# A change to a kernel

A Trainium2 kernel in raw Bass. Each change is traced through the code before it is run; then its result is given, and at the end why.

## The inputs

From the reference program:

~~~python
D_MODEL = 1024
BATCH = 1
SEQ = 512
DEPTH = 2
DEC_BATCH = 8
DEC_SEQ = 1
PAST_LEN = 4096
PAGE_SIZE = 128
D_MIX = 2 * D_MODEL
CONV_WIDTH = 4
CHUNK = 64
NORM_EPS = 1e-6
SSD_WIDTH = D_MIX // 2
SSD_HEAD_DIM = 64
SSD_HEADS = SSD_WIDTH // SSD_HEAD_DIM
SSD_GROUPS = 2
SSD_HPG = SSD_HEADS // SSD_GROUPS
SSD_STATE = 128
SSD_CONV_DIM = SSD_WIDTH + 2 * SSD_GROUPS * SSD_STATE
RET_WIDTH = D_MIX // 4
RET_HEADS = 4
RET_HEAD_DIM = RET_WIDTH // RET_HEADS
ROPE_BASE = 10000.0
LRU_WIDTH = D_MIX // 4
LRU_BLOCKS = 8
LRU_BLOCK_DIM = LRU_WIDTH // LRU_BLOCKS
LRU_C = 8.0
IN_WIDTH = SSD_WIDTH + SSD_CONV_DIM + SSD_HEADS + 4 * RET_WIDTH + 2 * LRU_WIDTH
PEER_KEYS = 128
PEER_EXPERTS = PEER_KEYS * PEER_KEYS
PEER_HEADS = 8
PEER_TOPK = 16
PEER_QUERY_DIM = 256
PEER_HALF = PEER_QUERY_DIM // 2
PEER_TOKEN_BLOCK = 256
kernel_name = 'hymba_ssd_retnet_rglru_peer_step'
~~~

The reference program's inputs, by name, type and shape:

~~~text
x_prompt: float32 [1, 512, 1024]
x_sample: float32 [8, 1, 1024]
state_ssd: float32 [2, 8, 16, 128, 64]
state_ssd_conv: float32 [2, 8, 3, 1536]
state_ret: float32 [2, 8, 4, 128, 128]
state_lru: float32 [2, 8, 512]
state_lru_conv: float32 [2, 8, 3, 512]
norm1_w: float32 [2, 1024]
w_in: float32 [2, 1024, 5648]
ssd_conv_w: float32 [2, 4, 1536]
ssd_conv_b: float32 [2, 1536]
ssd_dt_bias: float32 [2, 16]
ssd_a_log: float32 [2, 16]
ssd_d: float32 [2, 16]
ssd_norm_w: float32 [2, 1024]
lru_conv_w: float32 [2, 4, 512]
lru_conv_b: float32 [2, 512]
lru_wa: float32 [2, 8, 64, 64]
lru_ba: float32 [2, 512]
lru_wi: float32 [2, 8, 64, 64]
lru_bi: float32 [2, 512]
lru_lambda: float32 [2, 512]
w_out: float32 [2, 2048, 1024]
norm2_w: float32 [2, 1024]
peer_wq: float32 [2, 1024, 2048]
peer_keys: float32 [2, 8, 2, 128, 128]
peer_u: float32 [2, 16384, 1024]
peer_v: float32 [2, 16384, 1024]
final_norm_w: float32 [1024]
~~~

## The kernel

This version passes the check below. Parts that the changes do not touch are left out, as marked.

~~~python
from contextlib import ExitStack
import numpy as np
import concourse.bass as bass
from concourse import mybir
F32 = mybir.dt.float32
U32 = mybir.dt.uint32
ACT = mybir.ActivationFunctionType
ALU = mybir.AluOpType
AX = mybir.AxisListType
DEPTH, D, SEQ, NS = 2, 1024, 512, 8
T = SEQ + NS
HALF = T // 2
PAST = 4096
EPS = 1e-6
KT = D // 128
H_SSD, P_SSD, N_SSD = 16, 64, 128
H_RET, D_RET = 4, 128
KEYS, H_PEER, TOPK = 128, 8, 16
HC = 2 * H_PEER
SLOTS = H_PEER * TOPK
CH = 128
NCH = SEQ // CH
XBC, XR, KV, Q, Z, G, GATE = 0, 12, 16, 24, 28, 36, 40
NT = 44
Y_SSD, Y_RET, MIX = 16, 24, 28
UNITS = NT + 16 + 16
RING = 4
TILES_L = 1 + NT + 8 + 16
TT = T // 5
NBLK = T // TT
UBUF = 6
VBUF = 10
GRP = 2
NG = SLOTS // GRP
EXPERTS = KEYS * KEYS
ND = 4
STEPS = 73
EXP_AT = 76
ROWS_AT = 32
C_N1, C_N2, C_CW, C_CB, C_D, C_NW, C_BA, C_BI, C_LAM, NCOL = 0, 8, 16, 80, 96, 104, 112, 116, 120, 124
K_COS, K_SIN, K_PERM, K_ID, K_MASK, K_DM, K_GAM, K_TE, K_IOTA, K_ONE, K_FW, NCST = np.cumsum(
    [0, T, T, 128, 128, 128, 4 * CH, 4 * CH, 4, 128, 128, 8]).tolist()
CHEAD = 16
GAMMA_CH = [float((1.0 - 2.0 ** (-5 - h)) ** CH) for h in range(H_RET)]
GAMMA = [float(1.0 - 2.0 ** (-5 - h)) for h in range(H_RET)]
SCALE = D_RET ** -0.5
def decoder_step(nc, x, w, wdt, keys, u_tab, v_tab, cols, heads, cbuf, h0, wblk, s_ssd, s_ret, cst,
                 y, o_ssd_p, o_ret_p, o_tail, o_cbuf, o_lru, o_ssd_s, o_ret_s):
    with ExitStack() as ctx:
        def sb(name, shape):
            return ctx.enter_context(nc.sbuf_tensor(name, shape, F32))
        def sem(name):
            return ctx.enter_context(nc.semaphore(name))
# ... lines 54 to 56 left out
        C = sb("C", [128, NCST])
        mask = ctx.enter_context(nc.sbuf_tensor("mask", [128, 2, 128], mybir.dt.bfloat16))
# ... lines 59 to 68 left out
        c8 = sb("c8", [128, 6, 4])
        nA = sb("nA", [H_SSD, 1])
        PN = NT * T
        AN = PN + 11360
        AR = sb("AR", [128, AN])
        P = AR[:, 0:PN].rearrange("p (i t) -> p i t", t=T)
        top = [PN]
        def take(shape):
            n = int(np.prod(shape))
            ap = AR[:, top[0]:top[0] + n]
            top[0] += n
            assert top[0] <= AN, (top[0], AN)
            if len(shape) == 2:
                ap = ap.rearrange("p (a b) -> p a b", b=shape[1])
            if len(shape) == 3:
                ap = ap.rearrange("p (a b c) -> p a b c", b=shape[1], c=shape[2])
            return ap
# ... lines 86 to 98 left out
        S = take((H_SSD, P_SSD))
        Sr = take((H_RET, D_RET))
        top[0] = PN
# ... lines 102 to 106 left out
        top[0] = PN
        RW = H_SSD * P_SSD + H_SSD + H_RET * D_RET
# ... lines 109 to 111 left out
        sr_s_t = [take((H_RET, D_RET)) for _ in range(RING)]
        ab_s = take((H_SSD,))
        sdt = take((H_SSD,))
        rows_kept = take((4, T))
        R_CUM, R_NCUM, R_DT, R_TE = range(4)
        def row(i):
            return (rows_kept[0:H_SSD, i, :] if i < 4 else rows_tmp[0:H_SSD, i - 4, :])
        top[0] = PN + T
        rr, la, lt = (take((4, T)) for _ in range(3))
        top[0] = 0
# ... lines 122 to 132 left out
        pick = take((2, SLOTS))
# ... lines 134 to 140 left out
        dots = take((SLOTS,))
        act_d = take((SLOTS,))
        cf = take((SLOTS,))
        u_buf = [take((D,)) for _ in range(UBUF)]
        v_buf = [take((D,)) for _ in range(VBUF - RING)]
        v_buf += [ring[:, i, :, :].rearrange("p b c -> p (b c)") for i in range(RING)]
        PS = ctx.enter_context(nc.psum_tensor("PS", [128, 8, 512], F32))
        ident, ones = C[:, K_ID:K_ID + 128], C[:, K_ONE:K_ONE + 128]
        iota = C[:, K_IOTA:K_IOTA + 128]
        def halves(bank):
            return PS[:, bank:bank + 2, 0:HALF]
        def two(ap):
            return ap.rearrange("p (h t) -> p h t", h=2)
        def hs(i):
            return slice(i * HALF, (i + 1) * HALF)
# ... lines 156 to 160 left out
        raw, dt_raw = sem("raw"), sem("dt_raw")
        conv, act_x, mixin = sem("conv"), sem("act_x"), sem("mixin")
        rot_p, rot_x = sem("rot_p"), sem("rot_x")
# ... lines 164 to 168 left out
        ck_seg, ck_exp, ck_m = sem("ck_seg"), sem("ck_exp"), sem("ck_m")
        ck_y, ck_yr, ck_ye = sem("ck_y"), sem("ck_yr"), sem("ck_ye")
        ck_st, ck_S, st_p = sem("ck_st"), sem("ck_S"), sem("st_p")
        s_t, s_tk = sem("s_t"), sem("s_tk")
        s_rm, s_bc, s_new = sem("s_rm"), sem("s_bc"), sem("s_new")
        s_y, s_ye = sem("s_y"), sem("s_ye")
        ld_s, st_s = ([sem(f"{n}_s{i}") for i in range(RING)] for n in ("ld", "st"))
# ... lines 176 to 179 left out
        states_out, small_out = sem("states_out"), sem("small_out")
# ... lines 181 to 184 left out
        ld_ur = [sem(f"ld_ur{i}") for i in range(UBUF)]
        ld_vr = [sem(f"ld_vr{i}") for i in range(VBUF)]
        e_dot, e_act, e_cf, e_dg, e_mm = (sem(f"e_{n}") for n in ("dot", "act", "cf", "dg", "mm"))
        y_cp, y_tp, m_acc = sem("y_cp"), sem("y_tp"), sem("m_acc")
        st_y = sem("st_y")
        passed = sem("passed")
        v_seq, a_seq = sem("v_seq"), sem("a_seq")
        def apart(eng):
            eng.sem_inc(passed, 1)
        class Order:
            def __init__(self, eng, s):
                self.eng, self.s, self.n, self.settled = eng, s, 0, 0
            def restart(self):
                assert self.settled == self.n
                apart(self.eng)
                self.eng.sem_clear(self.s)
                self.n = self.settled = 0
            def mark(self, ins):
                ins.then_inc(self.s, 1)
                self.n += 1
            def settle(self):
                self.eng.wait_ge(self.s, self.n)
                self.settled = self.n
            def then(self, ins):
                self.mark(ins)
                self.settle()
        block = ctx.enter_context(nc.Block())
        @block.sync
        def _(sp):
            sp.dma_start(xT[:, :, :], x).then_inc(ld_x, 16)
            sp.dma_start(C[:, :], cst).then_inc(ld_x, 16)
            for s, n in ((w_free, RING), (pj_free, 2)):
                sp.sem_inc(s, n)
            for s in (small_out, states_out, ck_seg, ck_S, ck_ye, ck_st, ck_m, s_new, s_ye, s_bc, act_x, rot_x, *st_s):
                sp.sem_inc(s, 1)
            for l in range(DEPTH):
                def load_unit(g, s):
                    sp.dma_start(ring[:, s, :, :], w[l, g * RING + s]).then_inc(ld_w[s], 16)
                G_IN, G_OUT, freed, tiles = NT // RING, 4, (NT + 16) * l, l * TILES_L + NT + 1
                if l > 0:
                    sp.wait_ge(e_mm, l * NBLK * SLOTS)
                with sp.Fori(0, G_IN) as g:
                    for s in range(RING):
                        sp.wait_ge(w_free, freed + g * RING + s + 1)
                        load_unit(g, s)
                for g in range(G_OUT + 1):
                    for s in range(RING):
                        if g == 0:
                            sp.wait_ge(w_free, freed + NT + s + 1)
                        elif g % 2:
                            sp.wait_ge(w_half, l * KT + (g // 2) * RING + s + 1)
                        else:
                            sp.wait_ge(pj, tiles + (g // 2 - 1) * RING + s + 1)
                        load_unit(G_IN + g, s)
                with sp.Fori(1, 4) as g:
                    for s in range(RING):
                        sp.wait_ge(w_free, freed + NT + g * RING + s + 1)
                        load_unit(g + G_IN + G_OUT, s)
            sp.wait_ge(n_h, KT * (2 * DEPTH + 1))
            sp.dma_start(y, hT[:, :, :]).then_inc(st_y, 16)
            sp.wait_ge(st_y, 16)
        @block.gpsimd
        def _(pool):
            for l in range(DEPTH):
# ... lines 249 to 251 left out
                for dst, src in ((col[:, :], cols[l]), (head[:, :], heads[l]), (cb[:, :, :, :], cbuf[l]),
                                 (lru0[:, :, :], h0[l]), (blk[:, :, :], wblk[l]), (wd[:, :, :], wdt[l])):
                    pool.dma_start(dst, src).then_inc(ld_small, 16)
                pool.wait_ge(act_x, 16 * l + 16 + 1)
                pool.wait_ge(rot_x, 8 * l + 8 + 1)
                pool.wait_ge(dt_r, l + 1)
                apart(pool)
                with pool.Fori(0, NS // RING) as i:
                    for b in range(RING):
                        pool.wait_ge(st_s[b], 32 * (l * (NS // RING) + i) + 1)
                        apart(pool)
                        pool.dma_start(st_s_t[b], s_ssd[l, i * RING + b]).then_inc(ld_s[b], 16)
                        pool.dma_start(sr_s_t[b], s_ret[l, i * RING + b]).then_inc(ld_s[b], 16)
                pool.wait_ge(ck_0, l + 1)
                apart(pool)
                with pool.Fori(0, NCH) as c:
                    pool.wait_ge(ck_seg, 4 * (l * NCH + c) + 1)
                    rows = hT[0:H_SSD, 0:4, 0:SEQ].rearrange("p i (c j) -> p i c j", j=CH)
                    pool.tensor_copy(crow[0:H_SSD, :, :], rows[:, :, c, :]).then_inc(ck_r, 1)
                pool.wait_ge(ck_S, 7 * NCH * (l + 1) + 1)
                apart(pool)
                pool.dma_start(o_ssd_p[l], S.rearrange("p a b -> p (a b)")).then_inc(st_p, 16)
# ... lines 274 to 283 left out
                pool.dma_start(o_lru[l], lruo[:, :, :]).then_inc(st_small, 16)
                pool.wait_ge(x_mid, KT * l + KT)
                apart(pool)
                pool.dma_start(kT, keys[l]).then_inc(ld_keys, 16)
                pool.wait_ge(st_small, 48 * l + 48)
                pool.sem_inc(small_out, 1)
                for t in range(NBLK):
                    n = l * NBLK + t
                    pool.wait_ge(q_idx, n + 1)
                    for s in range(SLOTS):
                        g = n * SLOTS + s
                        row_at = bass.IndirectOffsetOnAxis(idx[t % 2][0:TT, s:s + 1], 0)
                        if g >= UBUF:
                            pool.wait_ge(e_dot, g - UBUF + 1)
                        pool.indirect_dma_start(u_buf[g % UBUF][0:TT], None, u_tab, row_at).then_inc(ld_ur[g % UBUF], 16)
                        if g >= VBUF:
                            pool.wait_ge(e_mm, g - VBUF + 1)
                        if s < RING:
                            pool.wait_ge(w_free, (l + 1) * (NT + 16) + RING)
                        pool.indirect_dma_start(v_buf[g % VBUF][0:TT], None, v_tab, row_at).then_inc(ld_vr[g % VBUF], 16)
            pool.wait_ge(st_p, 32 * DEPTH)
            pool.wait_ge(st_small, 48 * DEPTH)
        @block.tensor
        def _(pe):
            mm = pe.matmul
            def sums(src, bank, done, base):
                for k in range(KT):
                    pe.wait_ge(done, base + k + 1)
                    for h in range(2):
                        last = mm(PS[:, bank + h, 0:HALF], ones, src[:, k, hs(h)], start=(k == 0), stop=(k == KT - 1))
                return last
            def unit(l, g, s, b, k0, k1, src, first=True, final=True, normed=None):
                pe.wait_ge(ld_w[s], (l * (UNITS // RING) + g) * 16 + 16)
                for h in range(2):
                    for k in range(8):
                        if normed is not None and h == 0:
                            pe.wait_ge(n_h, normed + k + 1)
                        last = mm(PS[:, 2 * b + h, 0:HALF], ring[:, s, k, :], src[:, k0 + k, hs(h)],
                                  start=(first and k == 0), stop=(final and k == 7), skip_group_check=True)
                return last
            pe.wait_ge(ld_x, 32)
            for l in range(DEPTH):
                tile0 = l * TILES_L
                sums(hT, 0, n_sq, 2 * l * KT).then_inc(n_ss, 1)
                pe.wait_ge(ld_small, 96 * l + 96)
                pe.wait_ge(pj_free, tile0 + 1)
                for h in range(2):
                    for k in range(KT):
                        if h == 0:
                            pe.wait_ge(n_h, 2 * l * KT + k + 1)
                        last = mm(PS[0:H_SSD, 6 + h, 0:HALF], wd[:, k, :], hT[:, k, hs(h)], start=(k == 0), stop=(k == KT - 1))
                last.then_inc(pj, 1)
                def project(g, s):
                    pe.wait_ge(pj_free, tile0 + g * RING + s + 2)
                    unit(l, g, s, s % 2, 0, 8, hT).then_inc(pj, 1)
                with pe.Fori(0, 7) as g:
                    for s in range(RING):
                        project(g, s)
                for i in range(4):
                    project(7, i)
                    pe.wait_ge(raw, 28 * l + 28)
                    for j, t0 in enumerate((KV, Q)):
                        pe.wait_ge(rot_x, l * 8 + i * 2 + 1)
                        for h in range(2):
                            last = mm(PS[:, 4 + 2 * j + h, 0:HALF], C[:, K_PERM:K_PERM + 128],
                                      P[:, t0 + i, hs(h)], start=True, stop=True)
                        last.then_inc(rot_p, 1)
                pe.wait_ge(act_x, 16 * l + 16 + 1)
                pe.wait_ge(rot_x, 8 * l + 8 + 1)
                pe.wait_ge(dt_r, l + 1)
                for i in range(8):
# ... lines 355 to 427 left out
                    def outputs(q):
                        pe.wait_ge(ck_m, 12 * it + 3 * q + 3 + 1)
                        if q == 0:
                            pe.wait_ge(ck_tok, 4 * it + 3)
                        for r in range(4):
                            h = 4 * q + r
                            p0 = 64 * (h % 2)
                            o = PS[p0:p0 + 64, h // 8, (h // 2 % 4) * CH:(h // 2 % 4 + 1) * CH]
                            mm(o, vdt[:, h, :], dec[:, q % 2, r, :], start=True, stop=False, skip_group_check=True)
                            last = mm(o, S[:, h, :], ec[:, q % 2, r, :], start=False, stop=True, skip_group_check=True)
                        last.then_inc(ck_y, 1)
# ... lines 439 to 492 left out
                def scores(t):
                    n = l * NBLK + t
                    pe.wait_ge(q_sc, n)
                    for j in range(HC):
                        last = mm(PS[0:TT, 4 + j // 4, (j % 4) * KEYS:(j % 4 + 1) * KEYS], qT[:, j, t * TT:(t + 1) * TT], kT[:, j, :],
                                  start=True, stop=True)
                    last.then_inc(q_s, 1)
                def token_rows(t):
                    n = l * NBLK + t
                    if n > 0:
                        pe.wait_ge(x_cp, n)
                    if n > 1:
                        pe.wait_ge(m_acc, 2 * (n - 1))
                    for k in range(KT):
                        last = pe.transpose(PS[0:TT, 2 + k // 4, (k % 4) * 128:(k % 4 + 1) * 128], hT[:, k, t * TT:(t + 1) * TT], ident)
                    last.then_inc(x_tp, 1)
                def feature_rows(t):
                    n = l * NBLK + t
                    pe.wait_ge(y_cp, n + 1)
                    if t < NBLK - 1:
                        pe.wait_ge(x_cp, n + 2)
                    for k in range(KT):
                        last = pe.transpose(PS[:, 2 + k // 4, (k % 4) * TT:(k % 4 + 1) * TT], y_tok[0:TT, k * 128:(k + 1) * 128], C[0:TT, K_ID:K_ID + TT])
                    last.then_inc(y_tp, 1)
# ... lines 517 to 539 left out
        def _(act):
            A = act.activation
            own = Order(act, a_seq)
            def norm(m, ready, base, step):
                for k in range(KT):
                    if base + k * step > 0:
                        act.wait_ge(ready, base + k * step)
                    A(hT[:, k, :], xT[:, k, :], ACT.Square).then_inc(n_sq, 1)
                act.wait_ge(n_ss, m + 1)
                A(two(rs), halves(0), ACT.Sqrt, bias=eps[:, 0:1], scale=1.0 / D).then_inc(n_rt, 1)
            act.wait_ge(ld_x, 32)
            act.wait_ge(dt_q, 1)
            for l in range(DEPTH):
# ... lines 553 to 555 left out
                act.wait_ge(pj, tile0 + 1)
                A(two(dtr[0:H_SSD, :]), PS[0:H_SSD, 6:8, 0:HALF], ACT.Copy).then_inc(dt_raw, 1)
                def take_tile(g, s, func, done):
                    act.wait_ge(pj, tile0 + g * RING + s + 2)
                    own.then(A(two(P[:, g * RING + s, :]), halves(2 * (s % 2)), func))
                    act.sem_inc(pj_free, 1)
                    act.sem_inc(w_free, 1)
                    act.sem_inc(done, 1)
                def activate(g, s, func):
                    act.wait_ge(conv, 16 * l + g * RING + s + 1)
                    A(P[:, g * RING + s, :], cv[:, s % 2, :], func).then_inc(act_x, 1)
                def group_loop(a, b, func, done, post=None, post_func=None):
                    with act.Fori(a, b) as g:
                        own.restart()
                        for s in range(RING):
                            take_tile(g, s, func, done)
                            if post is not None:
                                activate(g - post, s, post_func)
                act.sem_inc(pj_free, 1)
                group_loop(0, 1, ACT.Copy, raw)
# ... lines 576 to 580 left out
                act.wait_ge(dt_q, 2 * l + 3)
                A(row(R_TE)[:, 0:SEQ], row(R_TE)[:, 0:SEQ], ACT.Exp).then_inc(dt_e, 1)
                A(row(R_CUM)[:, SEQ:T], row(4)[:, SEQ:T], ACT.Exp).then_inc(dt_e, 1)
                group_loop(2, 5, ACT.Copy, raw, 2, ACT.Silu)
                group_loop(5, 6, ACT.Copy, raw, 2, ACT.Copy)
                group_loop(6, 7, ACT.Copy, raw)
                group_loop(7, 8, ACT.Silu, mixin)
                with act.Fori(0, NS // RING) as i:
                    own.restart()
                    for s in range(RING):
                        n = l * NS + i * RING + s
                        take_tile(i + 8, s, ACT.Silu, mixin)
                        act.wait_ge(s_y, n + 1)
                        A(P[:, Y_SSD:Y_SSD + 12, bass.ds(i * RING + s + SEQ, 1)], PS[:, 7, H_SSD:H_SSD + 12].unsqueeze(2), ACT.Copy).then_inc(s_ye, 1)
                        act.dma_start(o_ssd_s[l, i * RING + s], st_s_t[s].rearrange("p a b -> p (a b)")).then_inc(st_s[s], 16)
                        act.dma_start(o_ret_s[l, i * RING + s], sr_s_t[s].rearrange("p a b -> p (a b)")).then_inc(st_s[s], 16)
                group_loop(10, 11, ACT.Gelu, mixin)
                act.wait_ge(act_x, 16 * l + 16 + 1)
                apart(act)
                act.wait_ge(rot_x, 8 * l + 8 + 1)
                apart(act)
                with act.Fori(0, NCH) as c:
# ... lines 603 to 668 left out
                def take_scores(t):
                    n = l * NBLK + t
                    act.wait_ge(q_s, n + 1)
                    A(s_sb[0:TT, :, :].rearrange("p a b -> p (a b)"), PS[0:TT, 4:8, :].rearrange("p a b -> p (a b)"), ACT.Copy).then_inc(q_sc, 1)
                def take_tokens(t):
                    n = l * NBLK + t
                    act.wait_ge(x_tp, n + 1)
                    A(hx[t % 2][0:TT, :], PS[0:TT, 2:4, :].rearrange("p a b -> p (a b)"), ACT.Copy).then_inc(x_cp, 1)
                def take_results(t):
                    n = l * NBLK + t
                    act.wait_ge(e_mm, (n + 1) * SLOTS)
                    A(y_tok[0:TT, :], PS[0:TT, 0:2, :].rearrange("p a b -> p (a b)"), ACT.Copy).then_inc(y_cp, 1)
                def gate_exps(t):
                    n = l * NBLK + t
                    act.wait_ge(q_sm, n + 1)
                    A(gate[t % 2][0:TT, :], gate[t % 2][0:TT, :], ACT.Exp).then_inc(q_ex, 1)
                def gelus(t, i):
                    g = (l * NBLK + t) * NG + i
                    act.wait_ge(e_dot, (g + 1) * GRP)
                    A(act_d[0:TT, i * GRP:(i + 1) * GRP], dots[0:TT, i * GRP:(i + 1) * GRP], ACT.Gelu).then_inc(e_act, 1)
                def diagonals(t, i):
                    g = (l * NBLK + t) * NG + i
                    act.wait_ge(e_cf, g + 1)
                    for r in range(GRP):
                        s = i * GRP + r
                        if g * GRP + r >= ND:
                            act.wait_ge(e_mm, g * GRP + r - ND + 1)
                        A(dg[s % ND][0:TT, :], C[0:TT, K_ID:K_ID + TT], ACT.Copy, scale=cf[0:TT, s:s + 1]).then_inc(e_dg, 1)
                take_scores(0)
                take_tokens(0)
                gate_exps(0)
                for t in range(NBLK):
                    if t < NBLK - 1:
                        take_scores(t + 1)
                    if t > 0:
                        take_results(t - 1)
                    gelus(t, 0)
                    for i in range(1, NG):
                        if i == EXP_AT // GRP and t < NBLK - 1:
                            gate_exps(t + 1)
                        gelus(t, i)
                        diagonals(t, i - 1)
                        if i == ROWS_AT // GRP + 2 and t < NBLK - 1:
                            take_tokens(t + 1)
                    diagonals(t, NG - 1)
                take_results(NBLK - 1)
            norm(2 * DEPTH, m_acc, 2 * NBLK * DEPTH, 0)
            for b in range(RING):
                act.wait_ge(st_s[b], 32 * DEPTH * (NS // RING) + 1)
        @block.vector
        def _(dve):
            own = Order(dve, v_seq)
            ts, tt, stt = dve.tensor_scalar, dve.tensor_tensor, dve.scalar_tensor_tensor
            def norm(m, w_col):
                dve.wait_ge(n_rt, m + 1)
                own.then(dve.reciprocal(rs, rs))
                for k in range(KT):
                    stt(hT[:, k, :], xT[:, k, :], w_col[:, k:k + 1], rs, ALU.mult, ALU.mult).then_inc(n_h, 1)
            def log1p_of(e, s, w, acc):
                own.then(ts(s, e, 2.0, None, ALU.add))
                own.then(dve.reciprocal(s, s))
                own.then(tt(s, e, s, ALU.mult))
                own.then(tt(w, s, s, ALU.mult))
                own.then(ts(acc, w, 1.0 / 17, None, ALU.mult))
                for k in (15, 13, 11, 9, 7, 5, 3):
                    own.then(stt(acc, acc, 1.0 / k, w, ALU.add, ALU.mult))
                own.then(stt(acc, acc, 1.0, s, ALU.add, ALU.mult))
# ... lines 736 to 739 left out
            for l in range(DEPTH):
# ... lines 741 to 795 left out
                own.restart()
                dve.wait_ge(raw, 28 * l + 28)
                apart(dve)
                with dve.Fori(0, 4) as i:
                    own.restart()
                    for j, t0 in enumerate((KV, Q)):
                        X = P[:, t0 + i, :]
                        dve.wait_ge(rot_p, 8 * l + i * 2 + j + 1)
                        own.mark(tt(two(rt[:, j, :]), halves(4 + 2 * j), two(C[:, K_SIN:K_SIN + T]), ALU.mult))
                        own.then(tt(X, X, C[:, K_COS:K_COS + T], ALU.mult))
                        tt(X, X, rt[:, j, :], ALU.add).then_inc(rot_x, 1)
                own.restart()
                dve.wait_ge(s_t, l + 1)
                own.mark(dve.tensor_copy(sdt[0:NS, :], PS[0:NS, 7, 0:H_SSD]))
                own.mark(dve.tensor_copy(tk_s[0:NS, D:D + H_SSD], PS[0:NS, 7, H_SSD:2 * H_SSD]))
                own.then(ts(tk_s[0:NS, D + H_SSD:RW], PS[0:NS, 6, :], SCALE, None, ALU.mult))
                own.then(tt(tk_s[0:NS, 0:D].rearrange("p (h q) -> p h q", q=P_SSD), PS[0:NS, 4:6, :].rearrange("p b (h q) -> p (b h) q", q=P_SSD),
                            sdt[0:NS, :].unsqueeze(2).to_broadcast([NS, H_SSD, P_SSD]), ALU.mult))
                with dve.Fori(0, NS // RING) as i:
                    for b in range(RING):
# ... lines 816 to 818 left out
                        s, r = st_s_t[b], sr_s_t[b]
                        dve.wait_ge(s_bc, n + 1)
                        ts(rm_s[0:NS, :], tk_s[0:NS, :], C[0:NS, bass.ds(i * RING + b + K_ID, 1)], None, ALU.mult).then_inc(s_rm, 1)
                        dve.wait_ge(ld_s[b], 32 * (l * (NS // RING) + i + 1))
                        for h in range(H_RET):
                            own.mark(ts(r[:, h, :], r[:, h, :], GAMMA[h], None, ALU.mult))
                        dve.wait_ge(s_bc, n + 1 + 1)
                        own.then(dve.tensor_copy(ab_s, PS[:, 7, 0:H_SSD]))
                        own.then(tt(s, s, ab_s.unsqueeze(2).to_broadcast([128, H_SSD, P_SSD]), ALU.mult))
# ... lines 828 to 844 left out
                with dve.Fori(0, NCH) as c:
# ... lines 846 to 848 left out
                    X = PS[:, 0:2, :].rearrange("p b (h q) -> p (b h) q", q=P_SSD)
# ... lines 850 to 913 left out
                with dve.Fori(0, 2) as g:
                    own.restart()
                    for m in range(RING):
                        dve.wait_ge(pj, tile0 + NT + 1 + g * RING + m + 1)
                        X = two(xT[:, g * RING + m, :])
# ... lines 919 to 924 left out
                R = slice(0, TT)
                grid = [TT, H_PEER, TOPK, TOPK]
                pair = s_top[R].rearrange("p (h c) j -> p h c j", c=2)
                def top_part(vals, rows, out, ids, part):
                    half, what = (0, 0, 0, 1, 1)[part], ("max", "find", "drop", "max", "find")[part]
                    o = slice(8 * half, 8 * half + 8)
                    for i in rows:
                        if what == "max":
                            own.mark(dve.max(out[R, i, o], vals[R, i, :]))
                        elif what == "find":
                            own.mark(dve.max_index(ids[R, i, o], out[R, i, o], vals[R, i, :]))
                        else:
                            own.mark(dve.match_replace(vals[R, i, :], out[R, i, o], vals[R, i, :], -3.0e38))
                def select(side):
                    return i_f[R].rearrange("p (h c) j -> p h c j", c=2)[:, :, side, :].unsqueeze(2).to_broadcast(grid)
                def choose(t, step):
                    n = l * NBLK + t
                    own.settle()
                    if step == 0:
                        dve.wait_ge(q_sc, n + 1)
                    if step < 40:
                        top_part(s_sb, range(2 * (step % 8), 2 * (step % 8) + 2), s_top, i_u, step // 8)
                    elif step == 40:
                        own.mark(dve.tensor_copy(i_f[R], i_u[R]))
                        own.mark(tt(cand[R].rearrange("p h (a b) -> p h a b", b=TOPK), pair[:, :, 0, :].unsqueeze(3).to_broadcast(grid),
                                    pair[:, :, 1, :].unsqueeze(2).to_broadcast(grid), ALU.add))
                    elif step < 61:
                        i = (step - 41) % 4
                        top_part(cand, range(2 * i, 2 * i + 2), c_top, sel, (step - 41) // 4)
                    elif step == 61:
                        sel1 = sel[R].rearrange("p h k -> p (h k)")
                        own.mark(ts(j_u[R, 0, :], sel1, 4, None, ALU.logical_shift_right))
                        own.mark(ts(j_u[R, 1, :], sel1, 15, None, ALU.bitwise_and))
                        tt(gate[t % 2][R].rearrange("p (h k) -> p h k", k=TOPK), c_top[R],
                           c_top[R, :, 0:1].to_broadcast([TT, H_PEER, TOPK]), ALU.subtract).then_inc(q_sm, 1)
                    elif step == 62:
                        own.mark(dve.tensor_copy(j_f[R], j_u[R]))
                    elif step < 69:
                        side, what = (step - 63) // 3, (step - 63) % 3
                        oh4 = oh[R].rearrange("p (h k) j -> p h k j", k=TOPK)
                        if what == 0:
                            own.mark(tt(oh[R], C[R, K_IOTA:K_IOTA + TOPK].unsqueeze(1).to_broadcast([TT, SLOTS, TOPK]),
                                        j_f[R, side, :].unsqueeze(2).to_broadcast([TT, SLOTS, TOPK]), ALU.is_equal))
                        elif what == 1:
                            own.mark(tt(oh4, oh4, select(side), ALU.mult))
                        else:
                            own.mark(dve.tensor_reduce(pick[R, side, :].unsqueeze(2), oh[R], AX.X, ALU.add))
                    elif step == 69:
                        own.mark(ts(pick[R, 0, :], pick[R, 0, :], float(KEYS), float(l * EXPERTS), ALU.mult, ALU.add))
                    elif step == 70:
                        tt(idx[t % 2][R, :], pick[R, 0, :], pick[R, 1, :], ALU.add).then_inc(q_idx, 1)
                        dve.wait_ge(q_ex, n + 1)
                        own.mark(dve.tensor_reduce(gsum[R, 0, :].unsqueeze(2), gate[t % 2][R].rearrange("p (h k) -> p h k", k=TOPK), AX.X, ALU.add))
                    elif step == 71:
                        own.mark(dve.reciprocal(gsum[R, 1, :], gsum[R, 0, :]))
                    elif step == 72:
                        g3 = gate[t % 2][R].rearrange("p (h k) -> p h k", k=TOPK)
                        own.mark(tt(g3, g3, gsum[R, 1, :].unsqueeze(2).to_broadcast([TT, H_PEER, TOPK]), ALU.mult))
                def dot(t, s):
                    g = (l * NBLK + t) * SLOTS + s
                    dve.wait_ge(ld_ur[g % UBUF], 16 * (g // UBUF + 1))
                    u = u_buf[g % UBUF][R, :]
                    dve.tensor_tensor_reduce(u, u, hx[t % 2][R, :], 1.0, 0.0, ALU.mult, ALU.add, dots[R, s:s + 1]).then_inc(e_dot, 1)
                def coefficients(t, i):
                    g = (l * NBLK + t) * NG + i
                    dve.wait_ge(e_act, g + 1)
                    o = slice(i * GRP, (i + 1) * GRP)
                    tt(cf[R, o], act_d[R, o], gate[t % 2][R, o], ALU.mult).then_inc(e_cf, 1)
                def add_results(t):
                    n = l * NBLK + t
                    dve.wait_ge(y_tp, n + 1)
                    for i in range(2):
                        X = xT[:, 4 * i:4 * i + 4, t * TT:(t + 1) * TT]
                        tt(X, X, PS[:, 2 + i, 0:4 * TT].rearrange("p (k c) -> p k c", c=TT), ALU.add).then_inc(m_acc, 1)
                for step in range(STEPS):
                    choose(0, step)
                for t in range(NBLK):
                    own.settle()
                    dve.wait_ge(x_cp, l * NBLK + t + 1)
                    for i in range(NG):
                        for r in range(GRP):
                            dot(t, i * GRP + r)
                        if i > 0:
                            coefficients(t, i - 1)
                        if i == 4 and t > 0:
                            add_results(t - 1)
                        for step in range(max(i - 6, 0) * GRP, max(i - 5, 0) * GRP):
                            if t < NBLK - 1 and step < STEPS:
                                choose(t + 1, step)
                    coefficients(t, NG - 1)
                add_results(NBLK - 1)
                dve.wait_ge(m_acc, 2 * NBLK * (l + 1))
            own.restart()
            norm(2 * DEPTH, C[:, K_FW:K_FW + 8])
def kernel(**inputs):
# ... lines 1020 to 1022 left out
    def feat(a):
        return a.reshape(DEPTH, -1, 128).transpose(0, 2, 1)
    stream = np.concatenate([i["x_prompt"][0], i["x_sample"][:, 0]])
    ins = {"x": stream.reshape(T, KT, 128).transpose(2, 1, 0)}
# ... lines 1027 to 1033 left out
    ins["w"] = np.concatenate([units(w_main), out_units, units(i["peer_wq"])], axis=1)
    ins["wdt"] = cut(2560, 2576).reshape(DEPTH, 8, 128, 16).transpose(0, 2, 1, 3)
    ins["keys"] = i["peer_keys"].reshape(DEPTH, HC, KEYS, 128).transpose(0, 3, 1, 2)
    ins["u_tab"] = i["peer_u"].reshape(DEPTH * EXPERTS, D)
    ins["v_tab"] = i["peer_v"].reshape(DEPTH * EXPERTS, D)
    convw = np.concatenate([i["ssd_conv_w"], i["lru_conv_w"]], axis=2)
    convb = np.concatenate([i["ssd_conv_b"], i["lru_conv_b"]], axis=1)
    ins["cols"] = np.concatenate([
# ... lines 1042 to 1046 left out
    cbuf = np.concatenate([i["state_ssd_conv"], i["state_lru_conv"]], axis=3)
# ... lines 1048 to 1059 left out
    ang = np.tile((inv[:, None] * pos[None, :]).astype(np.float32), (2, 1)).astype(np.float64)
# ... lines 1061 to 1067 left out
    gam = np.tile(np.concatenate([np.exp((np.arange(CH) + 1) * g) for g in lg])[None], (128, 1))
    te = np.stack([np.exp((CH - 1 - np.arange(CH)) * g) * SCALE for g in lg], axis=1)
    cst = np.concatenate([np.cos(ang), np.sin(ang), perm, np.eye(128), mask, dm, gam, te,
                          np.tile(np.arange(128.0)[None], (128, 1)), np.ones((128, 128))], axis=1).astype(np.float32)
# ... lines 1072 to 1075 left out
    nc = _bacc.Bacc("TRN2", target_bir_lowering=False, num_devices=1)
    ins = {n: np.ascontiguousarray(a, dtype=np.float32) for n, a in ins.items()}
    args = {n: nc.dram_tensor(n, a.shape, F32, kind="ExternalInput").ap() for n, a in ins.items()}
    args |= {n: nc.dram_tensor(n, s, F32, kind="ExternalOutput").ap() for n, s in outs.items()}
    decoder_step(nc, **args)
    r = _run(nc, [ins], core_ids=[0]).results[0]
    y = r["y"].transpose(2, 1, 0).reshape(T, D)
# ... lines 1083 to 1093 left out
~~~

## The check

Each version is built for the chip and then run in the instruction-level simulator with its race detector on. The run must end, and the outputs must be finite and agree with the reference within bounds. A version can fail by a data race, a semaphore race, a deadlock, NaN or inf, wrong values, a read of memory that it has not written, or a refusal by the build. The simulator fills memory that was never written with NaN and refuses most reads of bytes that still belong to an earlier tile. The race detector takes semaphore waits and drains, with what follows from them, as order. Queue order serves between TensorE's matmuls and transposes, except in the row-tile case below; on another engine it does not order a compute instruction's write after an earlier compute instruction's read, whatever the distance. It also counts as data races, when nothing orders them, two engines on one PSUM bank and 32-partition quadrant, reads included; two matmuls from different row tiles of one tiling mode into one bank and quadrant; and two Pool instructions in which different Q7 cores both read or both write the same 16 partitions, the cores being counted from each operand's start partition. A wait on an engine's compute instruction covers its earlier compute instructions. Most reads of SBUF or PSUM bytes last written under another tensor's name are refused, padding included.

## Change 1, to the kernel above

~~~diff
--- before.py
+++ after.py
@@ -28,13 +28,16 @@
 TILES_L = 1 + NT + 8 + 16
 TT = T // 5
 NBLK = T // TT
+GRP, NG = 1, KEYS
+NB, BT, EARLY = 1, 1, 1
 UBUF = 6
 VBUF = 10
-GRP = 2
-NG = SLOTS // GRP
+SG = 2
+NSG = SLOTS // SG
 EXPERTS = KEYS * KEYS
 ND = 4
 STEPS = 73
+TURNS = (0, 4, 5, 0), (4, 7, 4, 80)
 EXP_AT = 76
 ROWS_AT = 32
 C_N1, C_N2, C_CW, C_CB, C_D, C_NW, C_BA, C_BI, C_LAM, NCOL = 0, 8, 16, 80, 96, 104, 112, 116, 120, 124
@@ -44,7 +47,7 @@
 GAMMA_CH = [float((1.0 - 2.0 ** (-5 - h)) ** CH) for h in range(H_RET)]
 GAMMA = [float(1.0 - 2.0 ** (-5 - h)) for h in range(H_RET)]
 SCALE = D_RET ** -0.5
-def decoder_step(nc, x, w, wdt, keys, u_tab, v_tab, cols, heads, cbuf, h0, wblk, s_ssd, s_ret, cst,
+def decoder_step(nc, x, w, wdt, keys, u_tab, v_tab, cols, heads, cbuf, h0, wblk, s_ssd, s_ret, cst, gates, early,
                  y, o_ssd_p, o_ret_p, o_tail, o_cbuf, o_lru, o_ssd_s, o_ret_s):
     with ExitStack() as ctx:
         def sb(name, shape):
@@ -69,7 +72,7 @@
         c8 = sb("c8", [128, 6, 4])
         nA = sb("nA", [H_SSD, 1])
         PN = NT * T
-        AN = PN + 11360
+        AN = PN + 11376
         AR = sb("AR", [128, AN])
         P = AR[:, 0:PN].rearrange("p (i t) -> p i t", t=T)
         top = [PN]
@@ -112,7 +115,15 @@
         sr_s_t = [take((H_RET, D_RET)) for _ in range(RING)]
         ab_s = take((H_SSD,))
         sdt = take((H_SSD,))
+        take((16,))
         rows_kept = take((4, T))
+        top[0] = PN + 10 * T
+        r_in = [take((KT, 128)) for _ in range(2)]
+        r_out = [take((D,)) for _ in range(2)]
+        assert top[0] <= PN + 9296
+        u_rows = [nc.dram_tensor(f"u_rows{l}", (EXPERTS, D), F32, kind="Internal").ap() for l in range(DEPTH)]
+        u_tiles = [u.rearrange("(n p) d -> n p d", p=128) for u in u_rows]
+        v_rows = v_tab.rearrange("l i p e d -> (l i p e) d")
         R_CUM, R_NCUM, R_DT, R_TE = range(4)
         def row(i):
             return (rows_kept[0:H_SSD, i, :] if i < 4 else rows_tmp[0:H_SSD, i - 4, :])
@@ -185,6 +196,8 @@
         ld_ur = [sem(f"ld_ur{i}") for i in range(UBUF)]
         ld_vr = [sem(f"ld_vr{i}") for i in range(VBUF)]
         e_dot, e_act, e_cf, e_dg, e_mm = (sem(f"e_{n}") for n in ("dot", "act", "cf", "dg", "mm"))
+        r_ld, r_st = ([sem(f"r_{n}{i}") for i in range(2)] for n in ("ld", "st"))
+        r_tp, r_cp = sem("r_tp"), sem("r_cp")
         y_cp, y_tp, m_acc = sem("y_cp"), sem("y_tp"), sem("m_acc")
         st_y = sem("st_y")
         passed = sem("passed")
@@ -215,7 +228,7 @@
             sp.dma_start(C[:, :], cst).then_inc(ld_x, 16)
             for s, n in ((w_free, RING), (pj_free, 2)):
                 sp.sem_inc(s, n)
-            for s in (small_out, states_out, ck_seg, ck_S, ck_ye, ck_st, ck_m, s_new, s_ye, s_bc, act_x, rot_x, *st_s):
+            for s in (*r_st, small_out, states_out, ck_seg, ck_S, ck_ye, ck_st, ck_m, s_new, s_ye, s_bc, act_x, rot_x, r_cp, r_cp, *st_s):
                 sp.sem_inc(s, 1)
             for l in range(DEPTH):
                 def load_unit(g, s):
@@ -252,6 +265,17 @@
                 for dst, src in ((col[:, :], cols[l]), (head[:, :], heads[l]), (cb[:, :, :, :], cbuf[l]),
                                  (lru0[:, :, :], h0[l]), (blk[:, :, :], wblk[l]), (wd[:, :, :], wdt[l])):
                     pool.dma_start(dst, src).then_inc(ld_small, 16)
+                def load_tile(i, b):
+                    pool.dma_start(r_in[b], u_tab[l, i]).then_inc(r_ld[b], 16)
+                for b in range(2):
+                    load_tile(b, b)
+                with pool.Fori(0, KEYS // 2 - 1) as i:
+                    for b in range(2):
+                        pool.wait_ge(r_tp, l * KEYS + i * 2 + b + 1)
+                        load_tile(i * 2 + b + 2, b)
+                for b in range(2):
+                    pool.wait_ge(r_st[b], 16 * (KEYS // 2) * (l + 1) + 1)
+                    apart(pool)
                 pool.wait_ge(act_x, 16 * l + 16 + 1)
                 pool.wait_ge(rot_x, 8 * l + 8 + 1)
                 pool.wait_ge(dt_r, l + 1)
@@ -295,12 +319,12 @@
                         row_at = bass.IndirectOffsetOnAxis(idx[t % 2][0:TT, s:s + 1], 0)
                         if g >= UBUF:
                             pool.wait_ge(e_dot, g - UBUF + 1)
-                        pool.indirect_dma_start(u_buf[g % UBUF][0:TT], None, u_tab, row_at).then_inc(ld_ur[g % UBUF], 16)
+                        pool.indirect_dma_start(u_buf[g % UBUF][0:TT], None, u_rows[l], row_at).then_inc(ld_ur[g % UBUF], 16)
                         if g >= VBUF:
                             pool.wait_ge(e_mm, g - VBUF + 1)
                         if s < RING:
                             pool.wait_ge(w_free, (l + 1) * (NT + 16) + RING)
-                        pool.indirect_dma_start(v_buf[g % VBUF][0:TT], None, v_tab, row_at).then_inc(ld_vr[g % VBUF], 16)
+                        pool.indirect_dma_start(v_buf[g % VBUF][0:TT], None, v_rows, row_at, l * EXPERTS * D).then_inc(ld_vr[g % VBUF], 16)
             pool.wait_ge(st_p, 32 * DEPTH)
             pool.wait_ge(st_small, 48 * DEPTH)
         @block.tensor
@@ -336,9 +360,21 @@
                 def project(g, s):
                     pe.wait_ge(pj_free, tile0 + g * RING + s + 2)
                     unit(l, g, s, s % 2, 0, 8, hT).then_inc(pj, 1)
-                with pe.Fori(0, 7) as g:
-                    for s in range(RING):
-                        project(g, s)
+                def turn(i, b):
+                    n = l * KEYS + i
+                    pe.wait_ge(r_ld[b], 16 * (l * (KEYS // 2) + 1) + (i - b) * 8)
+                    pe.wait_ge(r_cp, n + 1)
+                    for k in range(KT):
+                        last = pe.transpose(PS[:, 4 + 2 * b + k // 4, (k % 4) * 128:(k % 4 + 1) * 128], r_in[b][:, k, :], ident)
+                    last.then_inc(r_tp, 1)
+                pe.wait_ge(dt_raw, l + 1)
+                for a, z, per, first in TURNS:
+                    with pe.Fori(a, z) as g:
+                        for s in range(RING):
+                            project(g, s)
+                            for r in range(per):
+                                turn((g - a) * (RING * per) + (first + s * per + r), (s * per + r) % 2)
+                pe.wait_ge(r_cp, KEYS * (l + 1) + 2)
                 for i in range(4):
                     project(7, i)
                     pe.wait_ge(raw, 28 * l + 28)
@@ -564,11 +600,22 @@
                 def activate(g, s, func):
                     act.wait_ge(conv, 16 * l + g * RING + s + 1)
                     A(P[:, g * RING + s, :], cv[:, s % 2, :], func).then_inc(act_x, 1)
+                def take_turned(i, b):
+                    n = l * KEYS + i
+                    act.wait_ge(r_tp, n + 1)
+                    act.wait_ge(r_st[b], 16 * l * (KEYS // 2) + (i - b) * 8 + 1)
+                    A(r_out[b], PS[:, 4 + 2 * b:6 + 2 * b, :].rearrange("p a b -> p (a b)"), ACT.Copy).then_inc(r_cp, 1)
+                    act.wait_ge(r_cp, n + 1 + 2)
+                    act.dma_start(u_tiles[l][i], r_out[b]).then_inc(r_st[b], 16)
                 def group_loop(a, b, func, done, post=None, post_func=None):
                     with act.Fori(a, b) as g:
                         own.restart()
                         for s in range(RING):
                             take_tile(g, s, func, done)
+                            if b <= 7:
+                                first, per = (0, 5) if b <= 4 else (80 - 64, 4)
+                                for r in range(per):
+                                    take_turned(g * (RING * per) + (first + s * per + r), (s * per + r) % 2)
                             if post is not None:
                                 activate(g - post, s, post_func)
                 act.sem_inc(pj_free, 1)
@@ -581,7 +628,8 @@
                 act.wait_ge(dt_q, 2 * l + 3)
                 A(row(R_TE)[:, 0:SEQ], row(R_TE)[:, 0:SEQ], ACT.Exp).then_inc(dt_e, 1)
                 A(row(R_CUM)[:, SEQ:T], row(4)[:, SEQ:T], ACT.Exp).then_inc(dt_e, 1)
-                group_loop(2, 5, ACT.Copy, raw, 2, ACT.Silu)
+                group_loop(2, 4, ACT.Copy, raw, 2, ACT.Silu)
+                group_loop(4, 5, ACT.Copy, raw, 2, ACT.Silu)
                 group_loop(5, 6, ACT.Copy, raw, 2, ACT.Copy)
                 group_loop(6, 7, ACT.Copy, raw)
                 group_loop(7, 8, ACT.Silu, mixin)
@@ -683,16 +731,16 @@
                     act.wait_ge(q_sm, n + 1)
                     A(gate[t % 2][0:TT, :], gate[t % 2][0:TT, :], ACT.Exp).then_inc(q_ex, 1)
                 def gelus(t, i):
-                    g = (l * NBLK + t) * NG + i
-                    act.wait_ge(e_dot, (g + 1) * GRP)
-                    A(act_d[0:TT, i * GRP:(i + 1) * GRP], dots[0:TT, i * GRP:(i + 1) * GRP], ACT.Gelu).then_inc(e_act, 1)
+                    g = (l * NBLK + t) * NSG + i
+                    act.wait_ge(e_dot, (g + 1) * SG)
+                    A(act_d[0:TT, i * SG:(i + 1) * SG], dots[0:TT, i * SG:(i + 1) * SG], ACT.Gelu).then_inc(e_act, 1)
                 def diagonals(t, i):
-                    g = (l * NBLK + t) * NG + i
+                    g = (l * NBLK + t) * NSG + i
                     act.wait_ge(e_cf, g + 1)
-                    for r in range(GRP):
-                        s = i * GRP + r
-                        if g * GRP + r >= ND:
-                            act.wait_ge(e_mm, g * GRP + r - ND + 1)
+                    for r in range(SG):
+                        s = i * SG + r
+                        if g * SG + r >= ND:
+                            act.wait_ge(e_mm, g * SG + r - ND + 1)
                         A(dg[s % ND][0:TT, :], C[0:TT, K_ID:K_ID + TT], ACT.Copy, scale=cf[0:TT, s:s + 1]).then_inc(e_dg, 1)
                 take_scores(0)
                 take_tokens(0)
@@ -703,14 +751,14 @@
                     if t > 0:
                         take_results(t - 1)
                     gelus(t, 0)
-                    for i in range(1, NG):
-                        if i == EXP_AT // GRP and t < NBLK - 1:
+                    for i in range(1, NSG):
+                        if i == EXP_AT // SG and t < NBLK - 1:
                             gate_exps(t + 1)
                         gelus(t, i)
                         diagonals(t, i - 1)
-                        if i == ROWS_AT // GRP + 2 and t < NBLK - 1:
+                        if i == ROWS_AT // SG + 2 and t < NBLK - 1:
                             take_tokens(t + 1)
-                    diagonals(t, NG - 1)
+                    diagonals(t, NSG - 1)
                 take_results(NBLK - 1)
             norm(2 * DEPTH, m_acc, 2 * NBLK * DEPTH, 0)
             for b in range(RING):
@@ -805,6 +853,9 @@
                         own.then(tt(X, X, C[:, K_COS:K_COS + T], ALU.mult))
                         tt(X, X, rt[:, j, :], ALU.add).then_inc(rot_x, 1)
                 own.restart()
+                for b in range(2):
+                    dve.wait_ge(r_st[b], 16 * (KEYS // 2) * (l + 1) + 1)
+                    apart(dve)
                 dve.wait_ge(s_t, l + 1)
                 own.mark(dve.tensor_copy(sdt[0:NS, :], PS[0:NS, 7, 0:H_SSD]))
                 own.mark(dve.tensor_copy(tk_s[0:NS, D:D + H_SSD], PS[0:NS, 7, H_SSD:2 * H_SSD]))
@@ -970,7 +1021,7 @@
                         else:
                             own.mark(dve.tensor_reduce(pick[R, side, :].unsqueeze(2), oh[R], AX.X, ALU.add))
                     elif step == 69:
-                        own.mark(ts(pick[R, 0, :], pick[R, 0, :], float(KEYS), float(l * EXPERTS), ALU.mult, ALU.add))
+                        own.mark(ts(pick[R, 0, :], pick[R, 0, :], float(KEYS), None, ALU.mult))
                     elif step == 70:
                         tt(idx[t % 2][R, :], pick[R, 0, :], pick[R, 1, :], ALU.add).then_inc(q_idx, 1)
                         dve.wait_ge(q_ex, n + 1)
@@ -986,9 +1037,9 @@
                     u = u_buf[g % UBUF][R, :]
                     dve.tensor_tensor_reduce(u, u, hx[t % 2][R, :], 1.0, 0.0, ALU.mult, ALU.add, dots[R, s:s + 1]).then_inc(e_dot, 1)
                 def coefficients(t, i):
-                    g = (l * NBLK + t) * NG + i
+                    g = (l * NBLK + t) * NSG + i
                     dve.wait_ge(e_act, g + 1)
-                    o = slice(i * GRP, (i + 1) * GRP)
+                    o = slice(i * SG, (i + 1) * SG)
                     tt(cf[R, o], act_d[R, o], gate[t % 2][R, o], ALU.mult).then_inc(e_cf, 1)
                 def add_results(t):
                     n = l * NBLK + t
@@ -1001,17 +1052,17 @@
                 for t in range(NBLK):
                     own.settle()
                     dve.wait_ge(x_cp, l * NBLK + t + 1)
-                    for i in range(NG):
-                        for r in range(GRP):
-                            dot(t, i * GRP + r)
+                    for i in range(NSG):
+                        for r in range(SG):
+                            dot(t, i * SG + r)
                         if i > 0:
                             coefficients(t, i - 1)
                         if i == 4 and t > 0:
                             add_results(t - 1)
-                        for step in range(max(i - 6, 0) * GRP, max(i - 5, 0) * GRP):
+                        for step in range(max(i - 6, 0) * SG, max(i - 5, 0) * SG):
                             if t < NBLK - 1 and step < STEPS:
                                 choose(t + 1, step)
-                    coefficients(t, NG - 1)
+                    coefficients(t, NSG - 1)
                 add_results(NBLK - 1)
                 dve.wait_ge(m_acc, 2 * NBLK * (l + 1))
             own.restart()
@@ -1034,8 +1085,8 @@
     ins["w"] = np.concatenate([units(w_main), out_units, units(i["peer_wq"])], axis=1)
     ins["wdt"] = cut(2560, 2576).reshape(DEPTH, 8, 128, 16).transpose(0, 2, 1, 3)
     ins["keys"] = i["peer_keys"].reshape(DEPTH, HC, KEYS, 128).transpose(0, 3, 1, 2)
-    ins["u_tab"] = i["peer_u"].reshape(DEPTH * EXPERTS, D)
-    ins["v_tab"] = i["peer_v"].reshape(DEPTH * EXPERTS, D)
+    ins["u_tab"] = i["peer_u"].reshape(DEPTH, NG, GRP * 128, 8, 128).transpose(0, 1, 4, 3, 2)
+    ins["v_tab"] = i["peer_v"].reshape(DEPTH, NG, GRP, 128, D).transpose(0, 1, 3, 2, 4)
     convw = np.concatenate([i["ssd_conv_w"], i["lru_conv_w"]], axis=2)
     convb = np.concatenate([i["ssd_conv_b"], i["lru_conv_b"]], axis=1)
     ins["cols"] = np.concatenate([
@@ -1076,6 +1127,8 @@
     nc = _bacc.Bacc("TRN2", target_bir_lowering=False, num_devices=1)
     ins = {n: np.ascontiguousarray(a, dtype=np.float32) for n, a in ins.items()}
     args = {n: nc.dram_tensor(n, a.shape, F32, kind="ExternalInput").ap() for n, a in ins.items()}
+    args["gates"] = nc.dram_tensor("gates", (NB, 128, KEYS * BT), F32, kind="Internal").ap()
+    args["early"] = nc.dram_tensor("early", (EARLY, 128, GRP * T), F32, kind="Internal").ap()
     args |= {n: nc.dram_tensor(n, s, F32, kind="ExternalOutput").ap() for n, s in outs.items()}
     decoder_step(nc, **args)
     r = _run(nc, [ins], core_ids=[0]).results[0]
~~~

### Trace

1. Hunks in order. Constants: `GRP, NG = 1, KEYS`, `SG`, `NSG`, `TURNS`. Signature and `kernel`: `gates` and `early`, Internal DRAM. Arena: `AN` grows 16 floats; `take((16,))` precedes `rows_kept`; `r_in`, `r_out` sit at PN+10T; `u_rows`, `u_tiles`, `v_rows` are new. Semaphores: `r_ld`, `r_st`, `r_tp`, `r_cp`; SP seeds `r_st` with 1 and `r_cp` with 2. Pool: tile loads, waits, new gather sources. PE: `turn` into banks 4 to 7. ACT: `take_turned`, split group loop, SG names. DVE: waits on `r_st`, step 69 without layer offset, SG names. Host: `u_tab`, `v_tab` re-laid.

2. Are all 128 tiles turned once, in one order on both engines? PE: `(0, 4, 5, 0)` gives 4·4·5 = 80, indices g·20+5s+r, 0 to 79. `(4, 7, 4, 80)` gives (g-4)·16+80+4s+r: g=4 starts at 80, g=6, s=3, r=3 gives 127. ACT for b<=4 uses g·20+5s+r; otherwise g·16+16+4s+r, and 4·16+16 = 80. Splitting `group_loop(2, 5...)` at 4 is what keeps g=2 and g=3 on the first formula. Group 1 must lie in the hidden lines 576 to 580; with an end of at most 4 it gets per=5. Groups 7 and up have b>=8 and turn nothing. Buffer `(s*per+r)%2` equals the parity of i, since 20, 16 and 80 are even.

3. Loads. Pool loads tiles 0 and 1; trip i=0 waits `r_tp` >= 1 and 2, then loads tiles 2 and 3; trip 62 waits 125 and 126 and loads 126 and 127. `turn` waits `r_ld[b]` >= 16·(64l+1)+(i-b)·8: 16 for i=0, 32 for i=2, 1024 for i=126. Exactly 64 loads per buffer. The next load on a buffer follows the transpose that waited for the previous one, so each semaphore has one DMA in flight, as the Trainium skill's DMA page requires.

4. `r_cp` starts at 2. `turn(n)` waits n+1, hence copies 0 to n-2 are done: bank pair b was last read by copy n-2. First: 1, met by the seeds. Middle n=64: 65, copies through 62. Last n=255: 256, copies through 253. ACT waits `n + 1 + 2`, its own copy, before the store. Could SP's seeds mix with ACT's increments? Copy 0 follows turn 0, which follows `project(0,0)`, which waits `ld_w`, whose DMA SP issues after both seeds. The increments therefore have a single order.

5. `r_st[b]` starts at 1. Copy i waits 1024l+(i-b)·8+1: 1 for i=0, 17 for i=2, 1009 for i=126. The store of tile i-2 is done before `r_out[b]` is overwritten. Final value is 1024(l+1)+1, exactly what Pool and DVE wait for.

6. PSUM. Projections write 2b+h with b=s%2, banks 0 to 3, and ACT reads `halves(2 * (s % 2))` there. Turns write 4+2b and 5+2b, 512 floats per bank. The dt projection wrote banks 6 and 7; `pe.wait_ge(dt_raw, l + 1)` closes the ACT read of it. In layer 1, banks 4 to 7 were last read by `take_scores`, earlier ACT work covered by the same wait. Rotation writes banks 4 to 7 after `r_cp` >= 128(l+1)+2, all copies. While ACT reads one pair, PE writes the other, so the same bank and quadrant never meet. The transposes' bit clearing stays in their own banks, where no accumulation is open.

7. Values. `u_tab[l,i]` is [d inner, k, e]; transposing `r_in[b][:, k, :]` puts row e, column k·128+d, so `r_out` row e is expert i·128+e in full. `u_tiles[l][i]` row p is row i·128+p. `v_rows` with GRP=1 is row l·16384+i·128+p. Step 69 drops the layer offset; `u_rows[l]` needs none, and the v gather passes `l * EXPERTS * D` as fifth argument. Read as an element offset it restores the layer; its meaning is the builder's, and the value D·16384 elements is consistent with it.

8. Who writes `u_rows` before the gather? All 128 ACT stores. Pool waits both `r_st` at their final values long before the gathers, so DRAM is written and ordered.

9. Arena. PN+5200, plus 4·1024, ends at PN+9296; the assert holds with equality. Provided `rows_kept` ends at the top, it starts at 11376-2080 = 9296: the 16 floats of padding exist for that, and the dt rows stay disjoint from `r_out`. `lt` covers PN+4680 to PN+6760, on `r_in` only; the LRU work comes after PE's `act_x` wait, behind all turns. The sample buffers are written by Pool DMAs and DVE, both behind `r_st`. Where `cv`, `rt` and `rows_tmp` lie is left out; an offset of 10T suggests they lie below it.

10. Layer 1: the first loads overwrite arena bytes that the expert stage may have used for `u_buf` or `v_buf`. Pool's own waits stop ten slots short of the last `e_mm`. Lines 249 to 251, left out, hold whatever wait opens the layer; they also guard the reload of `col` and `blk`. This cannot be closed from print, and it is no finding.

11. Deadlock? PE's turn 2 waits for copy 0; ACT reaches it after `take_tile(0,0)`, whose `pj` PE has already posted. `project(0,1)` needs `pj_free` tile0+3: two seeds and ACT's release after the dt copy give 3, so it proceeds. Later projections need releases ACT gives before its turned copies. ACT's `activate` waits on DVE conv of earlier groups, already projected. Pool's loop needs only `r_tp`. Nothing waits on Pool's later work during groups 0 to 6 in the printed lines.

12. Renaming. With SG=2, NSG=64, all printed group arithmetic is as before. A hidden use of `GRP`, `NG` in the PE expert loop would still multiply to 128 slots. `gates` and `early` are declared, never accessed. Operands are legal: fp32 transpose to PSUM, ACT reading PSUM to SBUF, DMAs between SBUF and DRAM only.

13. Weighing. No fault closes in the printed lines. The riskiest new access is the gather from `u_rows[l]`, closed by `pool.wait_ge(r_st[b], 16 * (KEYS // 2) * (l + 1) + 1)`. What stays open is the left-out arena layout and layer-opening wait, where a data race would appear. The forecast is a pass.

Verdict before the run: it passes the check (chance of passing: 77 in 100).

### Result

The version passed the check. It also gave the right result on a Trainium2 chip.

## Why change 1 passed

A near version failed with a data race:

~~~text
RaceCondition: Single-core race (core 0)
WRITE(AR) without proper synchronization with prior op READ(AR) that updates r_st1 to 1025, but this WRITE only waited on r_st1 >= 1009. The prior op is SDMA packets on HWDGE queue of Activation (qActDynamicHW) engines 0,1,2,3,4,5,6,7,8,9,10,11,12,13,14,15 (#127 on engine 0).
Prior Instruction I-21165 : ACT DMACopy wait:S[r_cp]>=130 out=[dt.float32@u_rows_set+16646144:[[1024, 128], [1, 1024]]] in=[dt.float32@AR_set+31152:[[34256, 128], [1, 1024]]] queue=qActDynamicHW mode=Copy oob_is_err=True cce_op=AluOpType.bypass single_packet=False ant_dge_precooked=True  update:S[r_st1]+=16
[cut]
~~~

From that version to this one (the hunks that bear on the fault; 4 others are left out):

~~~diff
--- before.py
+++ after.py
@@ -854,4 +854,7 @@
                         tt(X, X, rt[:, j, :], ALU.add).then_inc(rot_x, 1)
                 own.restart()
+                for b in range(2):
+                    dve.wait_ge(r_st[b], 16 * (KEYS // 2) * (l + 1) + 1)
+                    apart(dve)
                 dve.wait_ge(s_t, l + 1)
                 own.mark(dve.tensor_copy(sdt[0:NS, :], PS[0:NS, 7, 0:H_SSD]))
~~~

The easiest place to break is the reuse of `r_out` for the sample stage. In the message, AR offset 31152 minus PN = 22880 is 8272, the start of `r_out[1]`, which ends at 9296. Store #127 waits `r_cp` >= 130, so it is tile 127 of layer 0, and it raises `r_st1` to 1025.

The printed takes put `ab_s`, `sdt` and 16 spare floats directly before `rows_kept`. If that starts at PN+9296 (lines 109 to 111, which help to fix its start, are left out), `sdt` lies at PN+9264 to PN+9280, inside `r_out[1]`.

The 1009 is what ACT's copy 127 waits for. PE's `pe.wait_ge(r_cp, KEYS * (l + 1) + 2)` proves that copy, not the store that follows it. A DVE write behind PE's `s_t` would thus inherit 1009 only. The writer is cut from the message; likely it is the copy into `sdt`, since the next version adds `dve.wait_ge(r_st[b], 16 * (KEYS // 2) * (l + 1) + 1)` just before it. For layer 0 that is 1025, the store's full count.

The deciding rule is in the message: the overwrite must be ordered after the DMA's completion, and here a wait for an earlier value of its semaphore did not do that. The DMA page agrees that only the full increment means the transfer has landed. Pool's equal wait covers its loads into the sample state buffers.

The trace in hindsight. The forecast was right. Step 9 decided it, with "The sample buffers are written by Pool DMAs and DVE, both behind `r_st`", resting on step 5's final value 1024(l+1)+1. 

Step 13 named the gather from `u_rows[l]` as riskiest; the near run points instead to the overwrite of `r_out[1]`, which step 9 closed in one clause without working out that `sdt` would overlap it with `rows_kept` at PN+9296.

Steps 9 and 10 rested on left-out lines (arena layout, the wait opening the layer), and step 7 guessed the meaning of the fifth gather argument. For this run the pass settles all three: no race was reported, and the values agreed in the simulator and on the chip.

To carry over. When a new DMA reads scratch that shares arena bytes with a later stage, check that each engine that next writes those bytes waits for the last store's full semaphore count, itself or behind an engine that did; a wait on the copy that filled the scratch proves only those earlier stores that the copy's engine had waited for.
